# A change to a kernel

A Trainium2 kernel in raw Bass. Each change is traced through the code before it is run; then its result is given, and at the end why.

## The inputs

From the reference program:

~~~python
D_MODEL = 2048
BATCH = 1
SEQ = 256
DEPTH = 1
N_HEADS_ATTN = 8
HEAD_DIM = 128
N_IDX_HEADS = 16
IDX_DIM = 64
TOPK_MAX = 256
Q_BLOCK = 128
N_RET_HEADS = 8
RET_QK_DIM = 128
RET_V_DIM = 256
RET_CHUNK = 128
N_MEM = 256
N_MEM_HEADS = 4
MEM_HEAD_DIM = 256
D_FF = -(-8 * D_MODEL // (3 * 256)) * 256
ROPE_THETA = 10000.0
EPS = 1e-6
N_BRANCHES = 3
A_WIDTH = N_HEADS_ATTN * HEAD_DIM
IDX_Q_WIDTH = N_IDX_HEADS * IDX_DIM
RET_QK_WIDTH = N_RET_HEADS * RET_QK_DIM
RET_V_WIDTH = N_RET_HEADS * RET_V_DIM
MEM_WIDTH = N_MEM_HEADS * MEM_HEAD_DIM
COL_SIZES = (A_WIDTH, A_WIDTH, A_WIDTH, IDX_Q_WIDTH, IDX_DIM, N_IDX_HEADS,
             RET_QK_WIDTH, RET_QK_WIDTH, RET_V_WIDTH, RET_V_WIDTH, MEM_WIDTH, N_BRANCHES * D_MODEL)
COL_SPLITS = tuple(sum(COL_SIZES[:i + 1]) for i in range(len(COL_SIZES) - 1))
IN_COLS = sum(COL_SIZES)
DEPTH_2 = 2
N_A = DEPTH_2 // 2
N_B = DEPTH_2 - N_A
SSM_WIDTH = D_MODEL
SSM_GROUP = 16
SSM_GROUPS = SSM_WIDTH // SSM_GROUP
N_KV = 4
def setup_inputs(seed=0):
    out = dict(first_inputs(seed))
    for name, value in second_inputs(seed + 1).items():
        if name != "x":
            out[name + "_2"] = value
    return out
def setup_inputs(seed=0):
    import zlib
    import numpy as np
    out = dict(_drawn_inputs(seed))
    spreads = {}
    factors = {'g_mem': 6.442,
     'norm_g_2': 8.0,
     'mod_b_2': 8.0,
     'ssm_lam_re_2': 64.0,
     'ssm_lam_im_2': 3.712,
     'ssm_log_step_2': 4.01,
     'ssm_b_re_2': 5.117,
     'ssm_b_im_2': 4.981,
     'ssm_c_re_2': 5.218,
     'ssm_c_im_2': 5.082,
     'ssm_w_glu_2': 3.71,
     'ssm_b_glu_2': 8.0,
     'kv_norm_g_2': 8.0,
     'kv_mod_b_2': 8.0,
     'cmp_pe_2': 8.0,
     'cmp_w1_2': 2.725,
     'cmp_b1_2': 34.723,
     'cmp_b2_2': 64.0,
     'final_norm_g_2': 8.162}
    for name, (base, spread) in spreads.items():
        noise = np.random.default_rng([zlib.crc32(name.encode()), seed]).standard_normal(out[name].shape)
        drawn = base * np.exp(spread * noise) if base else spread * noise
        out[name] = __import__('jax').numpy.asarray(drawn.astype(out[name].dtype))
    for name, factor in factors.items():
        out[name] = (out[name] * factor).astype(out[name].dtype)
    return out
~~~

## The kernel

This version passes the check below. Parts that the changes do not touch are left out, as marked.

~~~python
from contextlib import ExitStack
import concourse.bass as bass
import numpy as np
from concourse import mybir
F32 = mybir.dt.float32
F32R = mybir.dt.float32r
I32 = mybir.dt.int32
ALU = mybir.AluOpType
ACT = mybir.ActivationFunctionType
AX = mybir.AxisListType.X
P = 128
S = 256
D = 2048
TT = S // P
KT = D // P
# ... lines 16 to 20 left out
FF_T = 5632 // P
NQ, NKV, HPG, HD = 16, 4, 4, 128
# ... lines 23 to 29 left out
RING, UNIT = 4, 2048
HALF = UNIT // 2
LEAD = 2
CHUNK = 512
KG = 4
FF_PARTS = (24, FF_T - 24)
# ... lines 36 to 50 left out
    for j, unit in enumerate(units):
# ... lines 52 to 55 left out
ORDER, B0, NB = [], {}, {}
BANKS = 0
_run = []
for _name, _units, _banks in PHASES:
# ... lines 60 to 71 left out
    B0[_name], NB[_name] = BANKS, _banks
    BANKS += _banks
POS = {x: n for n, x in enumerate(ORDER)}
# ... lines 75 to 77 left out
MIX_BODY = ORDER[POS[("unit", "mix", 0)]:][:MIX_TURN]
def segment(phase):
    out = []
    for x in ORDER[POS[("unit", phase, 0)]:]:
        if x[0] == "unit" and x[1] != phase:
# ... lines 83 to 86 left out
V = {n: i for i, n in enumerate(VECS)}
SSM_CHUNKS, PAIRS = D // P, 4
# ... lines 89 to 104 left out
def heads_in_turn(name, n, first=0):
    out = []
    for h in range(n + 2):
        out += [(name + "_logits", first + h)] * (h < n)
        out += [(name + "_turn", first + h - 1)] * (1 <= h <= n)
        out += [(name + "_values", first + h - 2)] * (h >= 2)
    return out
def spread(phase, tasks=()):
    out, done = [], 0
    units = segment(phase)
    n = sum(x[0] == "unit" for x in units)
    for step in units:
        out += [step]
        if step[0] == "unit":
            want = -(-len(tasks) * (step[2] + 1) // n)
            out += tasks[done:want]
            done = want
        elif step[2] == KT - 1:
            out += [("mod_turn", step[1], c) for c in range(4)]
    return out
def with_ropes(steps):
    out, due = [], []
    for s in steps:
        out += [s]
        if s[0] == "unit":
# ... lines 130 to 132 left out
def mixer_steps():
    att = heads_in_turn("att", N_ATT)
# ... lines 135 to 137 left out
    s = [("norm", "mem", j) for j in range(KT // 2)] + [("rms", "x")]
    s += spread("mk", [("norm", "x", j) for j in range(KT // 2)] + [("angles",)])
    s += spread("mv", [("s5_params",)]) + spread("mq")
    s += with_ropes(spread("ik") + spread("iq", heads_in_turn("mem", N_MEM)))
    s += with_ropes(spread("rq", idx[:9])) + with_ropes(spread("rk", idx[9:])) + spread("rv", topk)
    s += with_ropes(spread("aq", ret[:6])) + with_ropes(spread("ak", ret[6:12])) + spread("av", ret[12:])
    return s + spread("rg", att) + [("turn_y", j) for j in range(KT // 2)]
def nsa_steps():
# ... lines 146 to 163 stand in the diff
AFTER_MIX = [("turn_mix", j) for j in range(KT // 2)]
OUT, S5_OUT = spread("wo"), spread("so")
# ... lines 166 to 178 stand in the diff
        continue
    if _steps == "mix":
        SIDE.update({_s: _n + _k for _k, _s in enumerate(MIX_TURNS)})
        _n += MIX_LOOPS * len(MIX_TURNS)
        continue
    for _s in _steps:
# ... lines 185 to 191 stand in the diff
VALUES = [(x[0][:3] + "_values", x[1]) + ((1,) if x[0][:3] == "cmp" else ()) for x in _attn]
MASKED = {n: n - N_MEM for n in range(len(_attn))}
O_INDEX = {s: n for n, s in enumerate(x for x in NSA if x[0] in ("cmp_values", "sel_values", "win_values"))}
O_AFTER = [sum(1 for s in O_INDEX if (3 * s[1] if s[0] == "cmp_values" else 3 * (s[1] // HPG) + (1 if s[0][:3] == "sel" else 2)) <= c)
           for c in range(3 * NKV)]
HEADS = {s[:2]: n for n, s in enumerate(x for x in MIXER + NSA if x[0].endswith("_logits"))}
ROUNDED = {s: n for n, s in enumerate(
    x for x in MIXER + AFTER_MIX + BEFORE_FFN + BEFORE_S5 + NSA
    if x[0] in ("norm", "mem_values", "att_values", "turn_y", "turn_mix", "turn_o"))}
NORMS = {"mem": 0, "x": 1, "x1": 2, "x2": 3, "x3": 4, "out": 5}
NORM_PARTS = {"mem": 1, "x": 1, "x1": 2, "x2": 2, "x3": 4, "out": 4}
SQUARES = {n: 2 * sum(list(NORM_PARTS.values())[:k + 1]) for n, k in NORMS.items()}
RES_ADDED = {n: SQUARES[n] - SQUARES["x"] for n in ("x1", "x2", "x3", "out")}
HI = []
for _x in ORDER:
    HI.append((HI[-1] if HI else 0) + (_x[0] == "unit" and _x[1] != "cw"))
RUN = {}
for _g, _x in enumerate(ORDER):
    if _x[0] == "unit":
        _last = _x
    RUN[_last] = RUN.get(_last, 0) + 1
# ... lines 213 to 225 left out
def program(nc, A, out, x_kept):
    with ExitStack() as ctx:
# ... lines 228 to 244 left out
        work = sb("work", [P, 7, CHUNK])
# ... lines 246 to 276 left out
        s5 = sb("s5", [P, 5, S5_PAIRS])
# ... lines 278 to 366 left out
        late_landed, y_hi, y_cut, hn_hi, hn_cut = (sem(n) for n in ("late_landed", "y_hi", "y_cut", "hn_hi", "hn_cut"))
        x_stored = sem("x_stored")
        act_hi, act_cut = sem("ffn_hi"), sem("ffn_cut")
# ... lines 370 to 377 left out
        def read(n):
            return side_read[n % 4], n // 4 + 1
        def multiplied(phase, u):
            return units_done, 2 * POS[("unit", phase, u)] + 2
        def visited(step):
            if step[0] == "cmp_hidden":
                return [("unit", "cw", 2 * step[1] + half) for half in range(2)]
            return [step] if step[0] in ("unit", "mod") else []
        def emptied(b):
            return evacuated[b % 4], b // 4 + 1
        def last_banks(phase):
            return [emptied(B0[phase] + NB[phase] - 1 - i) for i in range(min(4, NB[phase]))]
        def last_reads(uses):
            return [read(n) for n in uses[-4:]]
        def norm_uses(tag):
            return [SIDE[("norm", tag, j)] for j in range(KT // 2)]
        NORM_TO = {"mem": (memT, vecs[:, V["g_mem"], :], None), "x": (hT, vecs[:, V["g_pre_mix"], :], None),
                   "x1": (h2T, vecs[:, V["g_pre_ffn"], :], None),
                   "x2": (h3T, gains[:, 0, :], modv[:, PIECES.index("s5_shift"), :]),
                   "x3": (hkvT, gains[:, 1, :], modv[:, PIECES.index("kv_shift"), :])}
# ... lines 398 to 400 left out
        def _(sp):
# ... lines 402 to 412 left out
            for k in range(2 * TT):
                sp.wait_ge(out_ready, k + 1)
                t, cols = k // 2, slice(k % 2 * (D // 2), (k % 2 + 1) * (D // 2))
# ... lines 416 to 418 left out
        def _(pe):
            def cut_half(phase, u, h, i=None, per=0):
                g = POS[("unit", phase, u)]
# ... lines 422 to 424 left out
            def release(mm, phase, u, h):
                mm.then_inc(units_done, 1 if h == 0 else 2 * RUN[("unit", phase, u)] - 1)
            def free_bank(b, i=None, uses=0):
                if b >= 4:
                    pe.wait_ge(evacuated[b % 4], b // 4 if i is None else i * uses + b // 4)
                return stream_bank(b)
            def free_side(n):
# ... lines 432 to 437 stand in the diff
                    slot = cut_half(phase, u, h, i, per)
# ... lines 439 to 444 stand in the diff
                                           start=(k == 0 and n == 0), stop=(k == KT - 1 and n == 2))
                    release(mm, phase, u, h)
            def n_unit(phase, u, x, kg, groups, b, i=None, per=0, uses=0):
                if kg == 0:
                    free_bank(b, i, uses)
                    free_bank(b + 1, i, uses)
# ... lines 451 to 456 stand in the diff
                                mm = pe.matmul(stream_bank(b + t), r32(x[part][:, kg * KG + kk, t * P:(t + 1) * P]),
                                               r32(w[:, slot, cols]), start=(kg == 0 and kk == 0 and n == 0),
                                               stop=(kg == groups - 1 and kk == KG - 1 and n == 2))
                    release(mm, phase, u, h)
            def turn_tokens(src, j, n):
                bank = free_side(n)
# ... lines 463 to 467 left out
            T_RHS = {"mk": memT, "mq": hT, "ik": hT, "iq": hT, "aq": hT, "ak": hT, "rq": hT, "rk": hT,
                     "su": h3T, "sz": h3T, "glu": yT, "kvt": hkvT, "nq": hnT}
            N_LHS = {"mv": memT, "av": hT, "rv": hT, "rg": hT, "wo": mixT, "fo0": actT, "fo1": actT, "so": zT,
                     "kvn": hkvT, "nz": hnT, "no": oT}
            def mod_turn(piece, c, n, i=None):
# ... lines 473 to 479 left out
                for k in range(4):
                    at = c * CHUNK + k * P
                    mm = pe.matmul(bank[:, k:k + 1], sums_of(piece)[:, at:at + P], ones[:, 0:1], start=True, stop=True)
                mm.then_inc(side_done, 1)
            def plain_unit(phase, u):
                if phase in T_RHS:
                    t_unit(phase, u, T_RHS[phase])
                else:
                    groups = {"fo0": FF_PARTS[0] // KG, "fo1": FF_PARTS[1] // KG}.get(phase, 4)
                    n_unit(phase, u, N_LHS[phase], u % groups, groups, B0[phase] + u // groups * 2)
# ... lines 490 to 503 left out
            def side(step):
                kind, n = step[0], SIDE[step]
                if kind == "norm":
# ... lines 507 to 509 left out
                    turn_tokens({"mem": mem_in, "x": x_in}.get(tag, xn), j, n)
                elif kind == "mod_turn":
                    mod_turn(step[1], step[2], n)
                elif kind == "rope":
                    r = ROPE[step]
                    bank = free_side(n)
                    pe.wait_ge(*emptied(B0[step[1]] + step[2]))
# ... lines 517 to 527 left out
                elif kind in ("idx_w_back", "ngate_back"):
                    m = N_IDX if kind == "idx_w_back" else 3 * NQ
                    bank = free_side(n)
                    pe.wait_ge(*read(SIDE[(kind[:5], 0)]))
# ... lines 532 to 558 left out
                elif kind == "mem_values":
# ... lines 560 to 562 left out
                    pe.wait_ge(*read(SIDE[("mem_turn", h)]))
# ... lines 564 to 572 left out
                elif kind == "att_values":
# ... lines 574 to 576 left out
                    pe.wait_ge(*read(SIDE[("att_turn", h)]))
# ... lines 578 to 584 left out
                elif kind in ("sel_values", "win_values"):
# ... lines 586 to 589 left out
                    pe.wait_ge(*read(SIDE[(kind[:3] + "_turn", h)]))
# ... lines 591 to 603 left out
                elif kind == "ret_values":
                    h = step[1]
                    bank = free_side(n)
                    pe.wait_ge(*read(SIDE[("ret_scores", h)]))
                    if h == 0:
                        for w in last_banks("rv"):
# ... lines 610 to 615 left out
                elif kind in ("turn_y", "turn_mix", "turn_o"):
                    src, done, value = {"turn_y": (rv, ret_gated, 8), "turn_mix": (mixed, mix_done, 1),
                                        "turn_o": (o_tok, o_added, O_ADDS)}[kind]
# ... lines 619 to 621 left out
                elif kind == "gate":
                    tag, j = step[1:]
                    bank = free_side(n)
                    pe.wait_ge(diag_ready, GATES[step] + 1)
# ... lines 626 to 629 left out
                elif kind == "cmp_hidden":
                    j = step[1]
                    bank = free_side(n)
                    for b in range(2):
                        pe.wait_ge(*emptied(B0["kvt"] + 2 * j + b))
                    for half in range(2):
                        g = POS[("unit", "cw", 2 * j + half)]
# ... lines 637 to 643 left out
                        mm.then_inc(units_done, 2 * RUN[("unit", "cw", 2 * j + half)])
                    pe.matmul(bank[:, 0:NKV * N_CMP], b1_rows[0:1, j, :], ones[0:1, 0:NKV * N_CMP], start=False,
                              stop=True).then_inc(side_done, 1)
                elif kind == "cmp_out":
                    j = step[1]
                    bank = free_side(n)
                    pe.wait_ge(*read(SIDE[("cmp_hidden", j)]))
# ... lines 651 to 657 left out
                elif kind == "cmp_logits":
                    g = step[1]
                    bank = free_side(n)
                    if g == 0:
                        pe.wait_ge(*read(SIDE[("cmp_out", 0)]))
                    for t in range(TT):
                        for h in range(HPG):
                            at = (t * HPG + h) * CMP_PAD
                            mm = pe.matmul(bank[:, at:at + N_CMP], qT[:, HPG * g + h, t * P:(t + 1) * P],
                                           kcT[:, g * N_CMP:(g + 1) * N_CMP], start=True, stop=True)
                    mm.then_inc(side_done, 1)
                elif kind == "cmp_turn":
                    a = HEADS[("cmp_logits", step[1])]
# ... lines 671 to 675 left out
                elif kind == "cmp_values":
                    g, t = step[1:]
                    a = HEADS[("cmp_logits", g)]
                    bank = free_side(n)
                    pe.wait_ge(*read(SIDE[("cmp_turn", g)]))
                    if g == 0:
                        pe.wait_ge(cmp_vblock, 1)
                    pe.matmul(bank, work[:, probT[a % 2], t * P:(t + 1) * P], v_blocks[:, g, :], start=True,
# ... lines 684 to 699 stand in the diff
            pe.wait_ge(consts_made, CONSTS_MADE)
            pe.wait_ge(consts_landed, 32)
            steps(MIXER)
            for w in last_reads([SIDE[("turn_y", j)] for j in range(8)]) + last_reads([SIDE[("att_values", N_ATT - 1)]]) \
                    + last_reads([SIDE[("mem_values", N_MEM - 1)]]):
                pe.wait_ge(*w)
            with pe.Fori(0, MIX_LOOPS) as i:
                for c in range(2):
                    u, b = c * 20, B0["mix"] + c * 12
                    for src, groups in ((o_aT, 2), (o_bT, 4), (o_cT, 2)):
                        for x, kgs in ((hT, 4), (src, groups)):
                            for kg in range(kgs):
                                n_unit("mix", u, x, kg, kgs, b, i, MIX_TURN, 6)
                                u += 1
                            b += 2
                for _, piece, c in MIX_TURNS:
                    mod_turn(piece, c, SIDE[("mod_turn", piece, c)], i)
# ... lines 717 to 724 stand in the diff
                steps(FFN_OUT[part])
            steps(BEFORE_S5)
            for w in last_banks("su"):
                pe.wait_ge(*w)
            def inputs(cc, q, i):
                n, buf = SSM_SIDE0 + cc * PAIRS + q, cc % 2
# ... lines 731 to 739 left out
            def outputs(cc, q, bank, i):
                pe.wait_ge(ssm_back, i * n_pairs + (cc * PAIRS + q + 1))
                back = ssm_buf[q][1:]
                for m, (k, turned, part) in enumerate(((0, 0, 0), (1, 1, 1), (2, 1, 0), (2, 0, 1))):
# ... lines 744 to 747 left out
            for n in range(SSM_SIDE0 - 4, SSM_SIDE0):
                pe.wait_ge(*read(n))
            pe.nop().then_inc(ssm_y, SSM_AHEAD)
            with pe.Fori(0, SSM_CHUNKS // SSM_BODY) as i:
                for q in range(PAIRS):
                    inputs(0, q, i)
                for cc in range(SSM_BODY):
                    b = B0["sz"] + 2 * cc
                    t_unit("sz", cc, h3T, i, SSM_BODY, 2, b)
                    bank = free_bank(b + 1, i, 2)
                    pe.wait_ge(ssm_cmul, i * SSM_BODY + cc + 1)
                    for q in range(PAIRS):
# ... lines 760 to 769 stand in the diff
            for t in range(TT):
                act.dma_start(mem_in[:, t, :], A["mem"][t * P:(t + 1) * P, :]).then_inc(mem_landed[t], 16)
            act.dma_start(cst[:, :], A["cst"]).then_inc(consts_landed, 16)
            act.dma_start(early[:, 0:512], A["early"]).then_inc(consts_landed, 16)
            act.dma_start(x_in, A["x"].rearrange("(t p) n -> p t n", p=P)).then_inc(x_landed, 16)
            act.dma_start(pos_i, A["positions"].broadcast_to([P, S])).then_inc(pos_landed, 16)
# ... lines 776 to 786 left out
            def squares_of_sum(tag, c):
                parts = NORM_PARTS[tag]
                cols = slice(c * D // parts, (c + 1) * D // parts)
                for t in range(TT):
# ... lines 791 to 793 left out
                    act.activation(xn[:, 1, 0:D // parts], xr[:, t, cols], ACT.Square,
# ... lines 795 to 822 left out
            def copy_bank(phase, b, dst, func=ACT.Copy):
                act.activation(dst, stream_bank(B0[phase] + b), func).then_inc(evacuated[(B0[phase] + b) % 4], 1)
            T_DST = {"mk": mkT, "mq": mqT, "su": uT, "sz": zT[1], "nq": qT}
# ... lines 826 to 837 left out
            def square(phase, c, t):
                n = (phase == "fo1") * 4 * TT + TT * c + t
# ... lines 840 to 842 left out
                act.activation(work[:, TMP[0], :], y[:, t, c * CHUNK:(c + 1) * CHUNK], ACT.Square,
                               accum_out=stat[:, at:at + 1]).then_inc(res_squares, 1)
            def unit(phase, u):
# ... lines 846 to 869 left out
                elif phase == "wo" and u % 4 == 3:
                    c = u // 4
                    act.wait_ge(*multiplied(phase, u))
                    for t in range(TT):
                        copy_bank(phase, 2 * c + t, y[:, t, c * CHUNK:(c + 1) * CHUNK])
                        act.wait_ge(*emptied(B0[phase] + 2 * c + t))
# ... lines 876 to 881 left out
                elif phase == "fo1" and (u + 1) % (FF_PARTS[1] // KG) == 0:
                    c = u // (FF_PARTS[1] // KG)
                    for t in range(TT):
                        act.wait_ge(*emptied(B0[phase] + 2 * c + t))
# ... lines 886 to 909 left out
            def side(step):
                kind, n = step[0], SIDE[step]
                done = side_read[n % 4]
                if kind == "norm":
                    tag, j = step[1:]
                    if tag in ("x2", "x3") and j == 0:
                        act.wait_ge(mod_gain, 1 if tag == "x2" else 2)
# ... lines 917 to 933 left out
                elif kind == "mem_logits":
                    a = HEADS[step]
                    act.wait_ge(head_max, a + 1)
                    if a >= 2:
                        act.wait_ge(*written(SIDE[TURNS[a - 2]]))
# ... lines 939 to 948 left out
                elif kind.endswith("_turn") and kind != "mod_turn":
                    a = HEADS[(kind[:3] + "_logits", step[1])]
                    act.wait_ge(*written(n))
                    if a >= 2:
                        act.wait_ge(*written(SIDE[VALUES[a - 2]]))
# ... lines 954 to 968 left out
                elif kind == "gate":
                    act.wait_ge(*written(n))
                    to = row if step[1] == "s5" else nsa_row
                    act.activation(to[:, step[2] * CHUNK:(step[2] + 1) * CHUNK], side_bank(n), ACT.Copy).then_inc(done, 1)
# ... lines 973 to 990 left out
            def steps(todo):
                for step in todo:
                    for x in visited(step):
                        cut(POS[x] + LEAD)
                    if step[0] == "unit":
                        unit(step[1], step[2])
                    elif step[0] in LOCAL:
                        if step[0] != "mod":
                            local(step)
                    else:
                        side(step)
# ... lines 1002 to 1010 left out
            with act.Fori(0, MIX_LOOPS) as i:
                for step in MIX_BODY:
                    cut(POS[step] + LEAD, i, MIX_TURN)
                    if step[0] != "unit" or step[2] + 1 not in MIX_GATES:
                        continue
                    m = MIX_GATES.index(step[2] + 1)
                    b = B0["mix"] + 4 * m
# ... lines 1018 to 1023 left out
            steps(AFTER_MIX)
            act.dma_start(xr, A["x"].rearrange("(t p) n -> p t n", p=P)).then_inc(x_again_landed, 16)
            act.dma_start(row, A["g_post_mix"].broadcast_to([P, D])).then_inc(rows_landed, 16)
            steps(OUT)
            branch_root(0)
            for c in range(NORM_PARTS["x1"]):
                squares_of_sum("x1", c)
            act.dma_start(row, A["g_post_ffn"].broadcast_to([P, D])).then_inc(rows_landed, 16)
            steps(BEFORE_FFN)
            for part, tiles in enumerate(FF_PARTS):
                ff = f"ff{part}"
                with act.Fori(0, tiles // 4) as i:
                    for u in range(8):
                        g = POS[("unit", ff, u)]
                        cut(g + LEAD, i, 8)
                        if u % 2:
                            act.wait_ge(units_done, i * 16 + (2 * g + 2))
                            act.activation(work[:, u // 2, 0:S], stream_bank(B0[ff] + u // 2)[:, 0:S],
                                           ACT.Silu).then_inc(ff_gate, 1)
                steps(FFN_OUT[part])
            branch_root(1)
            for c in range(NORM_PARTS["x2"]):
                squares_of_sum("x2", c)
            act.dma_start(x_kept.rearrange("(t p) n -> p t n", p=P), xr).then_inc(x_stored, 16)
            steps(BEFORE_S5)
# ... lines 1049 to 1064 left out
            with act.Fori(0, SSM_CHUNKS // SSM_BODY) as i:
                did.enter(i, 3 * SSM_BODY)
                def gelu(cc):
                    b = B0["sz"] + 2 * cc + 1
# ... lines 1069 to 1071 left out
                for cc in range(SSM_BODY):
# ... lines 1073 to 1077 left out
                    g = POS[("unit", "sz", cc)]
                    b = B0["sz"] + 2 * cc
# ... lines 1080 to 1086 left out
                gelu(SSM_BODY - 1)
                did.leave(SSM_CHUNKS // SSM_BODY)
            act.wait_ge(ssm_landed[0], 16 * (SSM_CHUNKS // 2 + 1))
            act.wait_ge(ssm_gelu, SSM_CHUNKS + SSM_GELU0)
            act.wait_ge(ssm_trig, SSM_CHUNKS + 1)
            act.wait_ge(ssm_turns, SSM_CHUNKS + 2)
# ... lines 1093 to 1104 stand in the diff
            def then(ins):
                did(ins)
                did.wait()
            def rms_scale(tag):
                n_norm, parts = NORMS[tag], NORM_PARTS[tag]
                dve.wait_ge(norm_squares, SQUARES[tag])
                then(dve.tensor_reduce(stat[:, 0:2], stat[:, 32:40].rearrange("p (t c) -> p t c", t=TT)[:, :, 0:parts], AX, ALU.add))
                dve.tensor_scalar(stat[:, 2:4], stat[:, 0:2], 1.0 / D, EPS, ALU.mult, ALU.add).then_inc(norm_mean, 1)
                dve.wait_ge(norm_root, n_norm + 1)
                then(dve.reciprocal(stat[:, 4:6], stat[:, 2:4]))
            def rms(tag, src, dst):
                rms_scale(tag)
                for c in range(D // CHUNK):
                    for t in range(TT):
                        cols = slice(c * CHUNK, (c + 1) * CHUNK)
# ... lines 1120 to 1133 left out
            def s5_states():
                lr, li, dt, w_, e_, a_, b_, c_ = (s5_raw[:, 0, :], s5_raw[:, 1, :], s5_dt, s5_tmp[0], s5_tmp[1], s5_tmp[2],
                                                 s5_tmp[3], s5_tmp[4])
                mag, turn, kre, kim, nkim = (s5[:, r, 0:SSM_CHUNKS * PAIRS] for r in range(5))
# ... lines 1138 to 1146 left out
                for _ in range(5):
# ... lines 1148 to 1175 left out
            def softmax_tail(a, n, p, masked):
# ... lines 1177 to 1179 left out
                else:
                    dve.wait_ge(*read(n))
# ... lines 1182 to 1216 left out
            def side(step):
# ... lines 1218 to 1244 left out
                elif kind == "rope":
# ... lines 1246 to 1261 left out
                    dve.wait_ge(*read(n))
# ... lines 1263 to 1269 left out
                elif kind == "idx_w_back":
# ... lines 1271 to 1274 left out
                    dve.wait_ge(*read(n))
                elif kind == "idx":
                    h = step[1]
                    dve.wait_ge(*read(n))
# ... lines 1279 to 1290 left out
                elif kind in ("att_logits", "sel_logits", "win_logits"):
# ... lines 1292 to 1294 left out
                    dve.wait_ge(*written(SIDE[TURNS[a - 2]]))
                    dve.tensor_tensor(p, flat2(side_bank(n)), selbias if kind == "att_logits" else causal,
                                      ALU.add).then_inc(done, 1)
                    dve.wait_ge(*read(n))
                    maximum(a, p, HD ** -0.5)
                    softmax_tail(a, n, p, True)
                elif kind == "ret_scores":
# ... lines 1302 to 1305 left out
                    if h >= 2:
                        dve.wait_ge(*written(SIDE[("ret_values", h - 2)]))
# ... lines 1308 to 1311 left out
                elif kind == "ret_values":
# ... lines 1313 to 1323 left out
                    if h == N_RET - 1:
                        dve.wait_ge(*read(n))
# ... lines 1326 to 1336 left out
                elif kind == "gate":
# ... lines 1338 to 1342 left out
                    if j >= 2:
                        dve.wait_ge(*written(SIDE[(kind, tag, j - 2)]))
# ... lines 1345 to 1351 left out
                elif kind == "cmp_out" and step[1] == 1:
# ... lines 1353 to 1357 left out
                    dve.wait_ge(*read(n))
# ... lines 1359 to 1362 left out
                    for q in range(4):
                        dve.wait_ge(hn_hi, q + 1)
                        whole, top_part = (x[:, 4 * q:4 * q + 4, :] for x in (hnT[1], hnT[0]))
                        dve.tensor_tensor(r32(whole), whole, as32(top_part), ALU.subtract).then_inc(hn_cut, 1)
                elif kind == "cmp_logits":
# ... lines 1368 to 1376 left out
                    if g:
                        dve.wait_ge(*written(SIDE[("cmp_turn", g - 1)]))
                    dve.tensor_tensor(p4, logit4, add, ALU.add).then_inc(done, 1)
                    dve.wait_ge(*read(n))
# ... lines 1381 to 1387 left out
                elif kind in ("cmp_values", "sel_values", "win_values"):
                    br = ("cmp", "sel", "win").index(kind[:3])
# ... lines 1390 to 1393 left out
                    if k == 0:
                        dve.wait_ge(*read(SIDE[("ngate_back", 0)]))
# ... lines 1396 to 1399 left out
                    if br == 0:
# ... lines 1401 to 1403 left out
                        dve.tensor_tensor(part.rearrange("p (h d) -> p h d", h=HPG),
                                          side_bank(n).rearrange("p (h d) -> p h d", h=HPG), head, ALU.mult).then_inc(done, 1)
                        dve.wait_ge(*read(n))
                        dve.tensor_tensor(o_tok[:, t, g * CHUNK:(g + 1) * CHUNK], part, zs[:, c % 2, t, :],
                                          ALU.mult).then_inc(o_added, 1)
                    else:
                        h = step[1]
                        part = work[:, TMP[1], 0:2 * P].rearrange("p (t d) -> p t d", t=TT)
                        gate = gates[:, :, br * NQ + h:br * NQ + h + 1].broadcast_to([P, TT, P])
# ... lines 1413 to 1415 left out
                        dve.wait_ge(*read(n))
                        then(dve.tensor_tensor(part, part, zs[:, c % 2, :, at:at + P], ALU.mult))
                        dve.tensor_tensor(o, o, part, ALU.add).then_inc(o_added, 1)
            def unit(phase, u):
# ... lines 1420 to 1430 left out
                elif phase == "rg" and u % 4 == 3:
                    c = u // 4
                    for t in range(TT):
                        dve.wait_ge(*emptied(B0[phase] + 2 * c + t))
                        yc = rv[:, t, c * CHUNK:(c + 1) * CHUNK]
                        dve.tensor_tensor(yc, yc, work[:, TMP[t], :], ALU.mult).then_inc(ret_gated, 1)
                elif phase == "fo1" and (u + 1) % (FF_PARTS[1] // KG) == 0:
                    dve.wait_ge(*multiplied(phase, u))
                    c = u // (FF_PARTS[1] // KG)
                    for t in range(TT):
                        b = B0[phase] + 2 * c + t
                        yc = y[:, t, c * CHUNK:(c + 1) * CHUNK]
                        dve.wait_ge(*emptied(B0["fo0"] + 2 * c + t))
# ... lines 1444 to 1449 left out
                elif phase == "glu" and u % 2:
# ... lines 1451 to 1457 left out
                    dve.tensor_tensor(r32(whole), whole, as32(top_part), ALU.subtract).then_inc(evacuated[(B0["glu"] + b) % 4], 1)
                elif phase in ("so", "no") and u % 4 == 3:
                    add_gated(2 if phase == "so" else 3, phase, u // 4)
            def cut(g, i=None, per=0, per_hi=0):
# ... lines 1462 to 1467 left out
                for h in range(2):
# ... lines 1469 to 1475 left out
                    _, piece, k = ORDER[g]
# ... lines 1477 to 1479 left out
                    if k == 0 and i is not None:
                        dve.wait_ge(side_done, i * 4 + SIDE[("mod_turn", MIX_PIECE, 0)])
                    elif k == 0 and ("mod_turn", piece - 1, 3) in SIDE:
                        dve.wait_ge(*written(SIDE[("mod_turn", piece - 1, 3)]))
                    if k == 0 and piece in (5, 6):
                        dve.wait_ge(act_cut, sum(FF_PARTS[:piece - 4]))
# ... lines 1486 to 1502 left out
            def steps(todo):
                for step in todo:
                    for x in visited(step):
                        cut(POS[x] + LEAD)
                    if step[0] == "unit":
                        unit(step[1], step[2])
                    elif step[0] in LOCAL:
                        if step[0] != "mod":
                            local(step)
                    else:
                        side(step)
# ... lines 1514 to 1518 left out
            def add_branch(n):
                did.wait()
                then(dve.tensor_reduce(stat[:, 40:42], stat[:, 32:40].rearrange("p (t c) -> p t c", t=TT), AX, ALU.add))
                dve.tensor_scalar(stat[:, 40:42], stat[:, 40:42], 1.0 / D, EPS, ALU.mult, ALU.add).then_inc(res_mean, 1)
# ... lines 1523 to 1531 left out
            def add_gated(n, phase, c):
                tag = "s5" if phase == "so" else "nsa"
                gate = row if phase == "so" else nsa_row
                if c == 0:
# ... lines 1536 to 1539 left out
                    for j in range(2):
                        dve.wait_ge(*written(SIDE[("gate", tag, 2 + j)]))
                dve.wait_ge(*multiplied(phase, 4 * c + 3))
                for t in range(TT):
                    b = B0[phase] + 2 * c + t
                    part, x = work[:, TMP[t], :], xr[:, t, c * CHUNK:(c + 1) * CHUNK]
                    if c:
                        dve.wait_ge(res_added, RES_ADDED["x2" if phase == "so" else "x3"] + TT * (c - 1) + t + 1)
                    dve.tensor_tensor(part, stream_bank(b), gate[:, c * CHUNK:(c + 1) * CHUNK],
                                      ALU.mult).then_inc(evacuated[b % 4], 1)
                    dve.wait_ge(*emptied(b))
                    dve.tensor_tensor(x, x, part, ALU.add).then_inc(res_added, 1)
                if phase == "no":
                    dve.wait_ge(final_row_landed, 16)
                    cols = slice(c * CHUNK, (c + 1) * CHUNK)
                    for t in range(TT):
                        dve.wait_ge(res_added, RES_ADDED["x3"] + TT * c + t + 1)
# ... lines 1557 to 1566 left out
            with dve.Fori(0, MIX_LOOPS) as i:
                for step in MIX_BODY:
# ... lines 1569 to 1572 left out
                    c, br = divmod(m, 3)
                    b = B0["mix"] + 4 * m + 2
                    dve.wait_ge(units_done, i * (2 * MIX_TURN) + (2 * POS[step] + 2))
                    for t in range(TT):
                        dst = mixed[:, t, bass.ds((i * 2 + c) * CHUNK, CHUNK)]
                        gate = work[:, (m % 2) * 2 + t, :]
                        dve.wait_ge(evacuated[(b - 2 + t) % 4], i * 6 + ((b - 2 + t) // 4 + 1))
                        if br == 0:
                            dve.tensor_tensor(dst, stream_bank(b + t), gate, ALU.mult).then_inc(evacuated[(b + t) % 4], 1)
                        else:
                            dve.tensor_tensor(gate, stream_bank(b + t), gate, ALU.mult).then_inc(mix_part, 1)
                            dve.wait_ge(mix_part, i * 8 + (c * 4 + (br - 1) * 2 + t + 1))
                            dve.wait_ge(evacuated[(b - 4 + t) % 4], i * 6 + ((b - 4 + t) // 4 + 1))
                            dve.tensor_tensor(dst, dst, gate, ALU.add).then_inc(evacuated[(b + t) % 4], 1)
# ... lines 1587 to 1598 left out
            for part, tiles in enumerate(FF_PARTS):
                ff = f"ff{part}"
                with dve.Fori(0, tiles // 4) as i:
                    for u in range(8):
                        g = POS[("unit", ff, u)]
                        cut(g + LEAD, i, 8, 8)
                        if u % 2 == 0:
                            continue
                        k = u // 2
                        b = B0[ff] + k
# ... lines 1609 to 1616 left out
                        dve.tensor_tensor(r32(low_part), whole, as32(top_part), ALU.subtract).then_inc(act_cut, 1)
                tile0 += tiles
                steps(FFN_OUT[part])
            add_branch(1)
            rms("x2", xr, xn)
# ... lines 1622 to 1626 left out
            steps(BEFORE_S5)
# ... lines 1628 to 1631 left out
            with dve.Fori(0, SSM_CHUNKS // SSM_BODY) as i:
# ... lines 1633 to 1642 left out
                def scans(cc, q):
                    p = cc * PAIRS + q
                    dve.wait_ge(ssm_rot, i * n_pairs + (p + 1))
                    col = s5[:, S_MAG, bass.ds(i * n_pairs + p, 1)]
# ... lines 1647 to 1656 left out
                def skip(cc):
                    b = B0["sz"] + 2 * cc + 1
# ... lines 1659 to 1665 left out
                for cc in range(SSM_BODY):
# ... lines 1667 to 1676 left out
                    cut(POS[("unit", "sz", cc)] + LEAD, i, SSM_BODY, SSM_BODY)
                skip(SSM_BODY - 1)
                did.leave(SSM_CHUNKS // SSM_BODY)
            dve.wait_ge(ssm_back, SSM_CHUNKS * PAIRS)
            for b in range(4):
                dve.nop().then_inc(side_read[b], SSM_CHUNKS)
            for q in range(4):
# ... lines 1684 to 1694 stand in the diff
                    z = y_out[:, t, half * (D // 2):(half + 1) * (D // 2)]
                    dve.tensor_scalar(z, z, stat[:, 4 + t:5 + t], None, ALU.mult).then_inc(out_ready, 1)
        @block.gpsimd
        def _(pool):
            did = Steps(pool, pool_steps)
            pool.memset(ones[:, :], 1.0).then_inc(consts_made, 1)
# ... lines 1701 to 1704 left out
            pool.memset(s5[:, :, :], 0.0).then_inc(consts_made, 1)
# ... lines 1706 to 1708 left out
            for w in last_banks("su"):
                pool.wait_ge(*w)
            pool.tensor_tensor(f4, times, s5[:, S_TURN, 0:PAIRS].unsqueeze(2).broadcast_to([P, PAIRS, S]),
# ... lines 1712 to 1715 left out
            pool.tensor_tensor(f4, times, s5[:, S_TURN, PAIRS:2 * PAIRS].unsqueeze(2).broadcast_to([P, PAIRS, S]),
                               ALU.mult).then_inc(ssm_turns, 1)
            n_pairs = SSM_BODY * PAIRS
            def c_times_factor(buf, states, count):
                c_re, c_im = (ssm_in[:, buf, SSM_B + k * P:SSM_B + (k + 1) * P].rearrange("p (q c) -> p q c", q=PAIRS)
                              for k in range(2))
                f_re, f_im, f_neg = (s5[:, r, states].unsqueeze(2).broadcast_to([P, PAIRS, 32])
# ... lines 1723 to 1738 left out
            with pool.Fori(0, SSM_CHUNKS // SSM_BODY) as i:
                did.enter(i, SSM_BODY * (6 + PAIRS))
                for cc in range(SSM_BODY):
# ... lines 1742 to 1752 left out
                    turn = s5[:, S_TURN, bass.ds(i * n_pairs + (cc + 2) * PAIRS, PAIRS)]
# ... lines 1754 to 1757 left out
            pool.wait_ge(*written(SIDE[("cmp_hidden", 1)]))
# ... lines 1759 to 1762 left out
def n_units(w):
    k, n = w.shape
    return w.reshape(k // (KG * P), KG, P, n // CHUNK, CHUNK).transpose(3, 0, 2, 1, 4).reshape(-1, P, UNIT)
def kernel(**inputs):
# ... lines 1767 to 1772 left out
    for name, n in (("aq", 1024), ("ak", 1024), ("av", 1024), ("iq", 1024), ("ik", 64), ("iw", 16), ("rq", 1024),
                    ("rk", 1024), ("rv", 2048), ("rg", 2048), ("mq", 1024), ("ga", D), ("gb", D), ("gc", D)):
# ... lines 1775 to 1779 left out
    ff = x["w_ffn_in"][0]
    mix = [n_units(cols["ga"]).reshape(4, 4, P, UNIT), n_units(x["w_branch_a"][0]).reshape(4, 2, P, UNIT),
# ... lines 1782 to 1826 left out
    gap = pos[None, :] - np.arange(P)[:, None]
# ... lines 1828 to 1842 left out
    step = np.repeat(x["ssm_log_step_2"][0][:, None], 64, 1)
# ... lines 1844 to 1847 left out
    for part, name in enumerate(("ssm_b_re_2", "ssm_b_im_2")):
# ... lines 1849 to 1853 left out
    for part, name in enumerate(("ssm_c_re_2", "ssm_c_im_2")):
# ... lines 1855 to 1872 left out
~~~

## The check

Each version is built for the chip and then run in the instruction-level simulator with its race detector on. The run must end, and the outputs must be finite and agree with the reference within bounds. A version can fail by a data race, a semaphore race, a deadlock, NaN or inf, wrong values, a read of memory that it has not written, or a refusal by the build. The simulator fills memory that was never written with NaN and refuses most reads of bytes that still belong to an earlier tile. The race detector takes semaphore waits and drains, with what follows from them, as order. Queue order serves between TensorE's matmuls and transposes, except in the row-tile case below; on another engine it does not order a compute instruction's write after an earlier compute instruction's read, whatever the distance. It also counts as data races, when nothing orders them, two engines on one PSUM bank and 32-partition quadrant, reads included; two matmuls from different row tiles of one tiling mode into one bank and quadrant; and two Pool instructions in which different Q7 cores both read or both write the same 16 partitions, the cores being counted from each operand's start partition. A wait on an engine's compute instruction covers its earlier compute instructions. Most reads of SBUF or PSUM bytes last written under another tensor's name are refused, padding included.

## Change 1, to the kernel above

~~~diff
--- before.py
+++ after.py
@@ -146,18 +146,31 @@
     s = [("norm", "x3", j) for j in range(KT // 2)] + spread("kvt")
     s += [("cmp_hidden", 0), ("cmp_hidden", 1)] + spread("kvn", [("cmp_out", 0), ("cmp_out", 1)])
     s += spread("nq", [("ngate", 0), ("ngate_back", 0)])
-    units = spread("nz")
-    s += units[:4]
+    behind = {}
+    def put(u, place, task):
+        behind.setdefault(u, []).append((place, task))
     for c in range(3 * NKV):
         g, br = divmod(c, 3)
+        u = 4 * c + 1
         if br == 0:
-            tasks = [("cmp_logits", g), ("cmp_turn", g), ("cmp_values", g, 0), ("cmp_values", g, 1)]
-        else:
-            tasks = heads_in_turn(("cmp", "sel", "win")[br], HPG, HPG * g)
-        ahead = units[4 * c + 4:4 * c + 8]
-        for u in range(4):
-            k = len(tasks) * u // 4, len(tasks) * (u + 1) // 4
-            s += ahead[u:u + 1] + tasks[k[0]:k[1]]
+            put(u, 2, ("cmp_logits", g))
+            put(u + 1, 1, ("cmp_turn", g))
+            for t in range(TT):
+                put(u + 3, 0, ("cmp_values", g, t))
+            continue
+        for j in range(HPG):
+            name, h = ("cmp", "sel", "win")[br], HPG * g + j
+            put(u + j, 2, (name + "_logits", h))
+            put(u + j + 1, 1, (name + "_turn", h))
+            put(u + j + 3, 0, (name + "_values", h))
+    def tasks(u):
+        return [task for _, task in sorted(behind.pop(u, []), key=lambda x: x[0])]
+    for step in spread("nz"):
+        s += [step]
+        if step[0] == "unit":
+            s += tasks(step[2])
+    for u in sorted(behind):
+        s += tasks(u)
     return s + [("turn_o", j) for j in range(KT // 2)]
 MIXER, NSA = mixer_steps(), nsa_steps()
 MIX_TURNS = [("mod_turn", MIX_PIECE, c) for c in range(4)]
@@ -166,13 +179,16 @@
 BEFORE_FFN = [("norm", "x1", j) for j in range(KT // 2)]
 FFN_OUT = [spread("fo0"), spread("fo1")]
 BEFORE_S5 = [("norm", "x2", j) for j in range(KT // 2)] + spread("su")
-BEFORE_S5_OUT = [("gate", "s5", j) for j in range(D // CHUNK)]
-BEFORE_NSA_OUT = [("gate", "nsa", j) for j in range(D // CHUNK)]
+def with_gate(phase, tag, first, gap):
+    out = []
+    for u in range(16):
+        out += [("unit", phase, u)] + [("gate", tag, j) for j in range(D // CHUNK) if first + gap * j == u]
+    return out
+S5_GLU, NSA_OUT = with_gate("glu", "s5", 6, 2), with_gate("no", "nsa", 0, 1)
 LOCAL = ("unit", "mod", "rms", "angles", "s5_params", "topk", "topk_end")
 SIDE = {}
 _n = 0
-for _steps in (MIXER, "mix", AFTER_MIX, OUT, BEFORE_FFN, *FFN_OUT, BEFORE_S5, "s5", BEFORE_S5_OUT, S5_OUT, NSA,
-               BEFORE_NSA_OUT):
+for _steps in (MIXER, "mix", AFTER_MIX, OUT, BEFORE_FFN, *FFN_OUT, BEFORE_S5, "s5", S5_GLU, S5_OUT, NSA, NSA_OUT):
     if _steps == "s5":
         SSM_SIDE0 = _n
         _n += SSM_CHUNKS * PAIRS
@@ -185,7 +201,7 @@
         if _s[0] not in LOCAL:
             SIDE[_s] = _n
             _n += 1
-GATES = {s: n for n, s in enumerate(BEFORE_S5_OUT + BEFORE_NSA_OUT)}
+GATES = {s: n for n, s in enumerate(x for x in S5_GLU + NSA_OUT if x[0] == "gate")}
 ROPE = {s: n for n, s in enumerate(x for x in MIXER if x[0] == "rope")}
 _attn = [x for x in MIXER + NSA if x[0].endswith("_logits")]
 TURNS = [(x[0][:3] + "_turn", x[1]) for x in _attn]
@@ -432,6 +448,16 @@
                 if n >= 4:
                     pe.wait_ge(*read(n - 4))
                 return side_bank(n)
+            def from_side(name, k, *tag):
+                return [] if k % 2 else [read(SIDE[(name, *tag, k // 2)])]
+            operand = {"mk": lambda k: from_side("norm", k, "mem"), "mq": lambda k: from_side("norm", k, "x"),
+                       "ff0": lambda k: from_side("norm", k, "x1"), "su": lambda k: from_side("norm", k, "x2"),
+                       "kvt": lambda k: from_side("norm", k, "x3"), "wo": lambda k: from_side("turn_mix", k),
+                       "no": lambda k: from_side("turn_o", k), "fo0": lambda k: [(act_cut, k + 1)],
+                       "fo1": lambda k: [(act_cut, FF_PARTS[0] + k + 1)],
+                       "glu": lambda k: [] if k % 4 else [(y_cut, k // 4 + 1)],
+                       "nq": lambda k: [] if k % 4 else [(hn_cut, k // 4 + 1)],
+                       "so": lambda k: [] if k % 2 else [emptied(B0["glu"] + k // 2)]}
             def t_unit(phase, u, x, i=None, per=0, uses=0, own_bank=None):
                 b, half = (B0[phase] + u // 2, (u % 2) * S) if own_bank is None else (own_bank, 0)
                 for h in range(2):
@@ -439,6 +465,8 @@
                     if h == 0:
                         bank = free_bank(b, i, uses) if half == 0 else stream_bank(b)
                     for k in range(h * KT // 2, (h + 1) * KT // 2):
+                        for w in operand[phase](k) if u == 0 and phase in operand else []:
+                            pe.wait_ge(*w)
                         cols = slice(k * P, (k + 1) * P)
                         for n, (w, part) in enumerate(((hi, 0), (hi, 1), (ring, 0))):
                             mm = pe.matmul(bank[:, half:half + S], r32(w[:, slot, cols]), r32(x[part][:, k, :]),
@@ -451,6 +479,8 @@
                 for h in range(2):
                     slot = cut_half(phase, u, h, i, per)
                     for kk in range(h * KG // 2, (h + 1) * KG // 2):
+                        for w in operand[phase](kg * KG + kk) if u == kg and phase in operand else []:
+                            pe.wait_ge(*w)
                         cols = slice(kk * CHUNK, (kk + 1) * CHUNK)
                         for t in range(TT):
                             for n, (part, w) in enumerate(((0, hi), (0, ring), (1, hi))):
@@ -684,16 +714,9 @@
                               stop=True).then_inc(side_done, 1)
                 else:
                     raise ValueError(kind)
-            first = {"mk": last_reads(norm_uses("mem")), "mq": last_reads(norm_uses("x")),
-                     "wo": last_reads([SIDE[("turn_mix", j)] for j in range(8)]), "ff0": last_reads(norm_uses("x1")),
-                     "fo0": [(act_cut, FF_PARTS[0])], "fo1": [(act_cut, FF_T)], "su": last_reads(norm_uses("x2")),
-                     "glu": [(y_cut, 4)], "so": last_banks("glu"), "kvt": last_reads(norm_uses("x3")),
-                     "nq": [(hn_cut, 4)], "no": last_reads([SIDE[("turn_o", j)] for j in range(8)])}
             def steps(todo):
                 for step in todo:
                     if step[0] == "unit":
-                        for w in first.get(step[1], []) if step[2] == 0 else []:
-                            pe.wait_ge(*w)
                         plain_unit(step[1], step[2])
                     elif step[0] not in LOCAL:
                         side(step)
@@ -717,8 +740,6 @@
             steps(AFTER_MIX + OUT + BEFORE_FFN)
             for part, tiles in enumerate(FF_PARTS):
                 ff = f"ff{part}"
-                for w in first[ff] if part == 0 else []:
-                    pe.wait_ge(*w)
                 with pe.Fori(0, tiles // 4) as i:
                     for u in range(8):
                         t_unit(ff, u, h2T, i, 8, 1)
@@ -760,10 +781,10 @@
                         outputs(cc, q, bank, i)
                         if cc + 1 < SSM_BODY:
                             inputs(cc + 1, q, i)
-            steps([("unit", "glu", u) for u in range(16)] + BEFORE_S5_OUT + S5_OUT)
+            steps(S5_GLU + S5_OUT)
             pe.wait_ge(late_landed, 16)
             steps(NSA)
-            steps(BEFORE_NSA_OUT + [("unit", "no", u) for u in range(16)])
+            steps(NSA_OUT)
         @block.scalar
         def _(act):
             did = Steps(act, act_steps)
@@ -1093,12 +1114,11 @@
             act.dma_start(xr, x_kept.rearrange("(t p) n -> p t n", p=P)).then_inc(x_again_landed, 16)
             for q in range(4):
                 act.activation(r32(yT[0][:, 4 * q:4 * q + 4, :]), uT[:, 4 * q:4 * q + 4, :], ACT.Copy).then_inc(y_hi, 1)
-            steps([("unit", "glu", u) for u in range(16)] + BEFORE_S5_OUT + S5_OUT)
+            steps(S5_GLU + S5_OUT)
             act.dma_start(early[:, 0:LATE], A["late"]).then_inc(late_landed, 16)
             steps(NSA)
-            steps(BEFORE_NSA_OUT)
             act.dma_start(final_row, A["final_norm_g"].broadcast_to([P, D])).then_inc(final_row_landed, 16)
-            steps([("unit", "no", u) for u in range(16)])
+            steps(NSA_OUT)
         @block.vector
         def _(dve):
             did = Steps(dve, dve_steps)
@@ -1684,11 +1704,11 @@
                 dve.wait_ge(y_hi, q + 1)
                 dve.tensor_tensor(r32(yT[1][:, 4 * q:4 * q + 4, :]), uT[:, 4 * q:4 * q + 4, :], as32(yT[0][:, 4 * q:4 * q + 4, :]),
                                   ALU.subtract).then_inc(y_cut, 1)
-            steps([("unit", "glu", u) for u in range(16)] + BEFORE_S5_OUT + S5_OUT)
+            steps(S5_GLU + S5_OUT)
             rms("x3", xr, xn)
             dve.wait_ge(late_landed, 16)
             steps(NSA)
-            steps(BEFORE_NSA_OUT + [("unit", "no", u) for u in range(16)])
+            steps(NSA_OUT)
             rms_scale("out")
             for t in range(TT):
                 for half in range(2):
~~~

### Trace

1. The hunks in order.
 - `nsa_steps`: attention tasks are keyed by the nz unit they follow. Logits come at u+j, turn at u+j+1, values at u+j+3. This touches SIDE numbers, `probT[a % 2]` and `zs[:, c % 2]`.
 - `with_gate`: the s5 gates now follow glu units 6, 8, 10, 12. The nsa gates now follow units 0, 1, 2, 3 of "no".
 - The SIDE loop and `GATES`: numbering is taken from `S5_GLU` and `NSA_OUT`.
 - `operand` and its two `pe.wait_ge` loops in `t_unit` and `n_unit`: waits per k tile in a phase's first pass.
 - `first` and its uses are removed, in `steps` and before the ff0 loop.
 - The PE, ACT and DVE tails run `S5_GLU + S5_OUT` and `NSA_OUT`. The `final_row` DMA now precedes the gates on ACT.

2. Attention order. For c=0, `cmp_logits` follows unit 1, `cmp_turn` unit 2, and both `cmp_values` unit 4. For c=1 (u=5), sel logits follow units 5–8, turns 6–9, values 8–11. For c=2 (u=9), win values follow 12–15. For c=11 (u=45), values follow 48–51. The units stop at 47, so the loop `for u in sorted(behind)` emits the remainder in order. No task is lost.

3. Do two `probT` slots suffice with values three units behind? Inside a unit the sort gives values, turn, logits. For a plain head a the stream is V(a-2), T(a), L(a+1). ACT's turn waits `written(SIDE[VALUES[a - 2]])`, and that V is earlier on PE. At the cmp junction, unit 4c+2 has V(win h2) and then T(cmp), which is exactly a-2. T(sel h0) at 4c+6 needs V(win h3), issued at 4c+3. The slots hold with no cycle.

4. Logits reuse: DVE's L(a) waits `written(SIDE[TURNS[a - 2]])`. T(a-2) stands one unit before L(a), so the producer is earlier in every stream. For cmp the wait is on `("cmp_turn", g - 1)`, twelve units back. Where `p4` lies is in left-out lines, so its aliasing is not settled here.

5. Gate values `zs[:, c % 2]`: chunk c is complete at unit 4c+3 and its values run at 4c+4..4c+7. Chunk c+2 completes at unit 4c+11. Values stay in chunk order (4c+4..4c+7, then 4c+8..), so the `O_AFTER` counts still describe a prefix of `O_INDEX`.

6. Operand waits. `from_side("norm", k, ...)` gives one read per pair of tiles: k=0 waits j=0, k=14 waits j=7. The old `first` waited for the last four reads, one per semaphore, and the new ones add up to that by k=14. For fo0, `u == kg` holds for u=0..5, giving `act_cut` 1..24. For fo1 it gives 25..44, the last being FF_T=44. For glu, k=0,4,8,12 wait `y_cut` 1..4, matching the four DVE cuts. nq does the same with `hn_cut`.

7. For so, k=0,2,..,14 waits `emptied(B0["glu"] + 0..7)`, and DVE's glu cut increments that bank's semaphore. In ff0 the waits sit inside the Fori as constants. These are threshold waits that stay met on later trips. Later column groups follow the first pass on the same PE queue, after the same waits. Removing `first` therefore leaves no printed operand unguarded.

8. Side numbering of the gates: units are in `LOCAL` and skipped, so each gate still takes the next SIDE number in the order all engines run. `GATES` is 0..3 for s5 and 4..7 for nsa. The `diag_ready` targets are therefore 5..8 for nsa.

9. s5 gates within glu. All four precede so in every stream, because the last follows glu unit 12 of 0..15. `add_gated` for "so" at unit 3 thus waits on gates already issued. Whether the diagonal's bytes overlap what glu's ACT and DVE steps use is in left-out lines, and stays open.

10. nsa gates within no. With first=0 and gap=1 the list is unit 0, gate 0, unit 1, gate 1, unit 2, gate 2, unit 3, gate 3, unit 4, and so on. Does anything in unit 3 need gate 3? On DVE, `elif phase in ("so", "no") and u % 4 == 3:` calls `add_gated(3, "no", 0)` at unit 3. Under `if c == 0:` stands `for j in range(2): dve.wait_ge(*written(SIDE[("gate", tag, 2 + j)]))`. With tag "nsa" these are gates 2 and 3.

11. Who makes gate 3 written? PE's gate step has `pe.wait_ge(diag_ready, GATES[step] + 1)`, here 8, before its matmuls. The gate branch of DVE's `side` waits for gate j-2 to be written, which is the reuse guard of a two-slot diagonal, so DVE is its writer. The increment itself is in left-out lines. No other printed engine's gate branch builds a diagonal: ACT's only waits `written(n)` and copies the bank, and the printed Pool lines hold no gate step.

12. Running it: DVE does gates 0, 1 and 2, bringing `diag_ready` to 7, then enters unit 3. Gate 2 gets written. The wait on gate 3 holds DVE inside `add_gated`. DVE's `side(("gate", "nsa", 3))` comes next in its own stream, so `diag_ready` stays at 7. PE finishes unit 3 and stops at gate 3 wanting 8. ACT stops at `written(n)` for the same gate. Each engine's stream is in program order, so nothing can pass the wait.

13. Could the old order hide the same cycle? There, `BEFORE_NSA_OUT` put all four gates before unit 0, so gate 3 was produced before `add_gated` waited. For "so" that still holds. Only gate 3 of nsa moved behind its consumer: gate 2, after unit 2, is in time.

14. The `final_row` DMA is now issued before ACT's gates. Its consumer still waits `final_row_landed` 16. That `final_row` does not alias `nsa_row` cannot be read from the printed lines.

15. Weighing: the pipeline reorder and the per-tile waits close on printed lines. The unseen overlaps (`p4`, the diagonal during glu) are only possible faults. The cycle between DVE's unit 3 of "no" and PE's gate 3 arises on every schedule. The forecast is a deadlock at the last output phase.

Verdict before the run: it deadlocks (chance of passing: 4 in 100).

### Result

The version deadlocked.

~~~text
DeadlockException: Deadlock detected!
simulate(): machine quiescent with 22 timeline(s) still parked — deadlock:
  Core 0: ACT waits for PE, PE waits for DVE, DVE waits for ACT.
  The program has branches, so an instruction said to be still to come may never run.
  Core 0: ACT is stuck at I-19619 (Activation, kernel.py:993): side_done (Sem116) is 376 and must be >= 377. PE I-15527 (Matmult, kernel.py:657) would add 1, but comes 3 instructions after I-15524, where PE is stuck.
  Core 0: PE is stuck at I-15524 (Matmult, kernel.py:657): diag_ready (Sem152) is 7 and must be >= 8. DVE I-25062 (TensorScalarPtr, kernel.py:1367) would add 1, but comes 12 instructions after I-25045, where DVE is stuck.
  Core 0: DVE is stuck at I-25045 (EventSemaphore, just before kernel.py:1568): side_bank0_read (Sem117) is 94 and must be >= 95. ACT I-19619 (Activation, kernel.py:993) would add 1, but ACT is stuck at it.
  Core 0: PL is stuck at I-25495 (EventSemaphore, just after kernel.py:1779): ba
~~~

## Trying a fix

Steps 10–12 found this cycle. ACT lacks `side_done` 377, PE `diag_ready` 8, DVE `side_bank0_read` 95: gate 3 has SIDE 376, and DVE likely waits for its copy in left-out `add_gated` lines. Emitting each gate before its unit supplies gate 3; first 7 keeps S5 unchanged.

~~~diff
--- before.py
+++ after.py
@@ -183,7 +183,7 @@
     out = []
     for u in range(16):
-        out += [("unit", phase, u)] + [("gate", tag, j) for j in range(D // CHUNK) if first + gap * j == u]
+        out += [("gate", tag, j) for j in range(D // CHUNK) if first + gap * j == u] + [("unit", phase, u)]
     return out
-S5_GLU, NSA_OUT = with_gate("glu", "s5", 6, 2), with_gate("no", "nsa", 0, 1)
+S5_GLU, NSA_OUT = with_gate("glu", "s5", 7, 2), with_gate("no", "nsa", 0, 1)
 LOCAL = ("unit", "mod", "rms", "angles", "s5_params", "topk", "topk_end")
 SIDE = {}
~~~

Gate 3 now stands before unit 3 of "no" on PE, ACT and DVE, so DVE builds its diagonal before `add_gated` waits. Gate and SIDE numbers are unchanged, and the S5 order is identical. The failing run already passed the reordered attention and the S5 gates without a reported race. The remaining risk is an overlap or a wrong value after unit 3, which the deadlock hid. Chance of passing: 87 in 100.

The patched version passed the check.

The run confirms that gate 3 ahead of unit 3 of "no" ends the deadlock, and that nothing it hid fails this check; the patched version was not run on a chip. It is a cure, and the S5 order stays as changed. Gates 0 to 2 also move ahead of units 0 to 2, which the fault did not require: gate 0 no longer has a unit of "no" before it to overlap. The try's "likely" wait in `add_gated` was a guess at left-out lines.

## Why change 1 failed

The deciding rule is from the code: each engine runs its own stream in order, so a wait cannot be met by a later step of that stream. Before the change, `BEFORE_NSA_OUT` ran all gates before any "no" unit. A chip would hang too: the Trainium skill, in its debugging-hangs guide, lists unsatisfiable semaphore waits as a cause (not run).

The trace in hindsight. The forecast of a deadlock was right. Steps 10 to 12 decided it; the message confirms DVE as the engine that raises `diag_ready`, which step 11 had partly inferred, since the increment is not printed.

Step 4 errs twice, harmlessly: "twelve units back" is eleven (4c+1 against 4c-10), and "one unit before L(a)" fails for sel h0 and sel h1, where (c being the cmp chunk; for sel h0, from the second group on) the turns at 4c+1 and 4c+2 precede the logits at 4c+5 and 4c+6 by four.

The wait quoted in step 10 is not the one that the message names: that is on `side_bank0_read`, for the read of the same gate, likely from the left-out lines of that block. The cycle is the same.

The doubts of steps 4, 9 and 14 rested on left-out lines; the patched version keeps those parts, and passed this check.

To carry over. When tasks are interleaved among the units of a phase, trace each wait in a unit back through the steps that must run to meet it, on every engine; none of them may stand behind that wait in the waiting engine's own step list. Here the unit on DVE needed a gate that DVE itself prepares one step later.
